# A change to a kernel

A Trainium2 kernel in raw Bass. Each change is traced through the code before it is run; then its result is given, and at the end why.

## The inputs

From the reference program:

~~~python
D_MODEL = 1024
BATCH = 1
SEQ = 512
DEPTH = 2
GRID_W = 64
CTX_LEN = 256
N_MIXERS = 4
KIND_POOL = 0
KIND_CONV = 1
KIND_MLA = 2
KIND_DIFF = 3
ATTN_KINDS = (KIND_MLA, KIND_DIFF)
Q_BLOCK = 128
ROPE_BASE = 10000.0
NORM_EPS = 1e-6
D_FF = 4 * D_MODEL
POOL_WINDOWS = (2, 4, 8, 16)
POOL_GROUP = D_MODEL // len(POOL_WINDOWS)
CONV_WIDTH = 3
MLA_HEADS = D_MODEL // 128
MLA_NOPE = 128
MLA_ROPE = 64
MLA_V = 128
MLA_Q_LORA = 3 * D_MODEL // 8
MLA_KV_LORA = D_MODEL // 4
MLA_SCALE = (MLA_NOPE + MLA_ROPE) ** -0.5
DIFF_HEADS = D_MODEL // 128
DIFF_HEAD_DIM = D_MODEL // (2 * DIFF_HEADS)
DIFF_SCALE = DIFF_HEAD_DIM ** -0.5
kernel_name = "hybrid_interleaved_diffusion_trunk"
_drawn_inputs = setup_inputs
def setup_inputs(seed: int = 0) -> dict:
    key = jax.random.key(seed)
    k = jax.random.split(key, 24)
    def nrm(i, shape, scale):
        return jax.random.normal(k[i], shape, jnp.float32) * scale
    n_pool = len(range(KIND_POOL, DEPTH, N_MIXERS))
    n_conv = len(range(KIND_CONV, DEPTH, N_MIXERS))
    n_mla = len(range(KIND_MLA, DEPTH, N_MIXERS))
    n_diff = len(range(KIND_DIFF, DEPTH, N_MIXERS))
    D = D_MODEL
    return dict(
        x=nrm(0, (BATCH, SEQ, D), 1.0),
        c=nrm(1, (BATCH, D), 1.0),
        ctx=nrm(2, (BATCH, CTX_LEN, D), 1.0),
        c_ctx=nrm(3, (D,), 1.0),
        ada_w=nrm(4, (DEPTH, D, 6 * D), 0.5 * D ** -0.5),
        ada_b=nrm(5, (DEPTH, 6 * D), 0.02),
        norm_g=1.0 + nrm(6, (DEPTH, 4, D), 0.05),
        ffn_w1=nrm(7, (DEPTH, D, D_FF), D ** -0.5),
        ffn_w2=nrm(8, (DEPTH, D_FF, D), D_FF ** -0.5),
        pool_w=nrm(9, (n_pool, len(POOL_WINDOWS), POOL_GROUP, POOL_GROUP), POOL_GROUP ** -0.5),
        pool_scale=1.0 + nrm(10, (n_pool, D), 0.1),
        conv_in_w=nrm(11, (n_conv, D, 3 * D), D ** -0.5),
        conv_w=nrm(12, (n_conv, CONV_WIDTH, D), CONV_WIDTH ** -0.5),
        conv_out_w=nrm(13, (n_conv, D, D), D ** -0.5),
        mla_w_down=nrm(14, (n_mla, D, MLA_Q_LORA + MLA_KV_LORA + MLA_ROPE), D ** -0.5),
        mla_g_q=1.0 + nrm(15, (n_mla, MLA_Q_LORA), 0.05),
        mla_g_kv=1.0 + nrm(16, (n_mla, MLA_KV_LORA), 0.05),
        mla_w_uq=nrm(17, (n_mla, MLA_Q_LORA, MLA_HEADS * (MLA_NOPE + MLA_ROPE)), MLA_Q_LORA ** -0.5),
        mla_w_ukv=nrm(18, (n_mla, MLA_KV_LORA, MLA_HEADS * (MLA_NOPE + MLA_V)), MLA_KV_LORA ** -0.5),
        mla_w_o=nrm(19, (n_mla, MLA_HEADS * MLA_V, D), (MLA_HEADS * MLA_V) ** -0.5),
        diff_w_qkv=nrm(20, (n_diff, D, 3 * D), D ** -0.5),
        diff_lambda=nrm(21, (n_diff, 4, DIFF_HEAD_DIM), 0.1),
        diff_g_subln=1.0 + nrm(22, (n_diff, 2 * DIFF_HEAD_DIM), 0.05),
        diff_w_o=nrm(23, (n_diff, D, D), D ** -0.5),
    )
def setup_inputs(seed=0):
    import zlib
    import numpy as np
    out = dict(_drawn_inputs(seed))
    spreads = {}
    factors = {}
    for name, (base, spread) in spreads.items():
        noise = np.random.default_rng([zlib.crc32(name.encode()), seed]).standard_normal(out[name].shape)
        drawn = base * np.exp(spread * noise) if base else spread * noise
        out[name] = __import__('jax').numpy.asarray(drawn.astype(out[name].dtype))
    for name, factor in factors.items():
        out[name] = (out[name] * factor).astype(out[name].dtype)
    return out
~~~

## The kernel

This version passes the check below. Parts that the changes do not touch are left out, as marked.

~~~python
from contextlib import ExitStack
import concourse.bass as bass
from concourse import mybir
F32 = mybir.dt.float32
F32R = mybir.dt.float32r
ALU = mybir.AluOpType
ACT = mybir.ActivationFunctionType
P = 128
D = 1024
NC = D // P
T = 512
NT = T // P
FF = 4096
EPS = 1e-6
WINDOWS = (2, 4, 8, 16)
GROUP = D // len(WINDOWS)
UK, UN = 4, 512
BANKS = UN // P
QUARTERS = 4
QF = FF // QUARTERS
Q_UNITS = 8
POOL_U = 0
FFN_U = (1, 1 + 4 * Q_UNITS + 16)
CONV_U = 1 + 4 * Q_UNITS
OUT_U = CONV_U + 12
UNITS = FFN_U[1] + 4 * Q_UNITS
RAW_SLOTS = 2
CV_GROUPS = (0, 1, 3, 4)
CV_COLS = (0, 256, 128, 384)
SHIFT_M, SCALE_M, GATE_M, SHIFT_F, SCALE_F, GATE_F = range(6)
FIRST_SEGS = (SCALE_M, SHIFT_M, GATE_M, SCALE_F, SHIFT_F)
LATER_SEGS = 7
ADA_SLOTS = 3
ADA_FIRST = len(FIRST_SEGS) * NC
ADA_DVE = 3 * NC
ADA_Q = 2 * LATER_SEGS
LOOP_Q = QUARTERS - 1
LAST_STEPS = (3, 3, 3, 3, 2, 0, 0, 0)
ADA_ORDER = (*range(2 * NC), *range(ADA_DVE, ADA_DVE + 4), *range(2 * NC, ADA_DVE), *range(ADA_DVE + 4, ADA_FIRST))
Y_SLOTS = 2
ORDER_SLOTS = (0, 1, 2, 5, 6) + tuple(i % 5 if i < 4 * NC else i % 3 for i in range(5, ADA_FIRST))
FIRST_SLOTS = tuple(ORDER_SLOTS[ADA_ORDER.index(a)] for a in range(ADA_FIRST))
V_ADA_B = 0
V_NORM_G = 2 * 6 * NC
V_POOL = V_NORM_G + 2 * 4 * NC
V_CONV = V_POOL + NC
V_C = V_CONV + 3 * NC
V_END = V_C + NC
R_BANK, R2_BANK, Y_BANK, XV_BANK = 6, 5, (0, 7, 7, 7), (1, 4, 4)
ADA_STEPS = (4, 4, 4, 6, 7, 8, 10, 12, 16)
ROW_BANKS = (6, 3)
def trunk(nc, x, c, ada_w, ada_b, norm_g, ffn_w1, ffn_w2, pool_w, pool_scale, conv_in_w, conv_w, conv_out_w, out):
    with ExitStack() as ctx:
        def sb(name, shape, dt=F32):
            return ctx.enter_context(nc.sbuf_tensor(name, shape, dt))
        def sem(name):
            return ctx.enter_context(nc.semaphore(name))
# ... lines 58 to 67 left out
        ada_sum = sb("ada_sum", [P, LATER_SEGS, D])
# ... lines 69 to 73 left out
        silu_t = sb("silu_t", [P, 4, NC])
# ... lines 75 to 79 left out
        ones = sb("ones", [P, P])
# ... lines 81 to 84 left out
        ps = ctx.enter_context(nc.psum_tensor("ps", [P, 8, T], F32))
# ... lines 86 to 89 left out
        diag_x = work[:, 0, 1, :].rearrange("p (j q) -> p j q", j=NT)
        xn_tok = ada_sum[:, 3:7, :]
        h_pool = work[:, :, 2, :]
        x_squares = work[:, :, 2, :]
        bands = sums[:, :, :].rearrange("p a t -> p (a t)").rearrange("p (g t) -> p g t", g=len(WINDOWS))
        ends = [work[:, e, 1, :].rearrange("p (g t) -> p g t", g=len(WINDOWS)) for e in range(2)]
        ada_row = ada_sum[0:1, 3:5, :]
        def ada_slot(a):
            s = FIRST_SLOTS[a]
            if s >= 5:
                return y[:, 2 * s - 6:2 * s - 4, :].rearrange("p a t -> p (a t)")
            return ada_raw[:, s, :] if s < ADA_SLOTS else raw[:, 1, (s - ADA_SLOTS) * D:(s - ADA_SLOTS + 1) * D]
        def ada_value(a):
            return 16 * ORDER_SLOTS[:ADA_ORDER.index(a) + 1].count(FIRST_SLOTS[a])
        flat = ada_sum[:, :, :].rearrange("p s d -> p (s d)")
# ... lines 105 to 109 left out
        ada_in = [sem(f"ada_in{s}") for s in range(max(FIRST_SLOTS) + 1)]
        consts_ready, ident_zero, eps_ready = sem("consts_ready"), sem("ident_zero"), sem("eps_ready")
        vec_turned, vec_ready = sem("vec_turned"), sem("vec_ready")
        exp_ready, silu_step = sem("exp_ready"), sem("silu_step")
        x_turned, x_copied = sem("x_turned"), sem("x_copied")
        w_hi_ready, w_lo_ready, w_lo_by_pool = sem("w_hi_ready"), sem("w_lo_ready"), sem("w_lo_by_pool")
        unit_done, bank_done = sem("unit_done"), sem("bank_done")
        ada_used, ada_cols, mod_step, mod_ready, sums_zero = sem("ada_used"), sem("ada_cols"), sem("mod_step"), sem("mod_ready"), sem("sums_zero")
        bands_step, bands_ready = sem("bands_step"), sem("bands_ready")
        xn_ready, xn_turned, windowed, window_copied = sem("xn_ready"), sem("xn_turned"), sem("windowed"), sem("window_copied")
        ada_rows, row_copied = sem("ada_rows"), sem("row_copied")
        mean_scale = sem("mean_scale")
        pool_mean, pool_h, pool_diff = sem("pool_mean"), sem("pool_h"), sem("pool_diff")
        relu_done, hid_hi, hid_sq, hid_lo = sem("relu_done"), sem("hid_hi"), sem("hid_sq"), sem("hid_lo")
        y_zero, y_sum, pool_gate_ready = sem("y_zero"), sem("y_sum"), sem("pool_gate_ready")
        y_sq, v_ready, v_sq = sem("y_sq"), sem("v_ready"), sem("v_sq")
        yy_added, xv_ready, xv_added, x_sq = sem("yy_added"), sem("xv_ready"), sem("xv_added"), sem("x_sq")
        yy_cols, xv_cols, xx_step, xx_ready = sem("yy_cols"), sem("xv_cols"), sem("xx_step"), sem("xx_ready")
        rms_ready, rcp_ready, diag_ready, bcast_done = sem("rms_ready"), sem("rcp_ready"), sem("diag_ready"), sem("bcast_done")
# ... lines 129 to 136 left out
        def pair(u):
            return (u - 1) // 2
        def unit_wait(eng, first, pairs):
            if first:
                eng.wait_ge(unit_done, pairs + 1)
            else:
                eng.wait_ge(bank_done, NC + BANKS * (pairs + 1))
        def raw_value(u):
            n = 0
            for v in range(u % 2, u + 1, 2):
                n += 32 if CONV_U <= v < OUT_U and (v - CONV_U) // 2 in CV_GROUPS else 16
            return n
        def col(base, chunk):
            return vec[:, base + chunk:base + chunk + 1]
        GATES = ((0, 2), (0, 5), (1, 2), (1, 5))
        INPUTS = ((0, 3), (1, 0), (1, 3))
        VECTORS = ((0, 0, SCALE_M, 0), (1, 0, SHIFT_M, 1),
                   (2, 0, GATE_M, 5),
                   (None, 0, SCALE_F, 2), (None, 0, SHIFT_F, 7),
                   (0, 0, GATE_F, 0),
                   (1, 1, SHIFT_M, 1), (2, 1, SCALE_M, 2), (3, 1, GATE_M, 3),
                   (4, 1, SHIFT_F, 1), (5, 1, SCALE_F, 2), (6, 1, GATE_F, 3))
        AT_BOUNDARY = ((3, 4, None), (6, 7, 8), (9, 10, 11))
        GATE_MADE = (3, 6, 9, 12)
        INPUT_MADE = (5, 8, 11)
        SECOND = (None, CONV_U + 1, FFN_U[1] + 1)
        def add_wait(eng, sem_x, value):
            if isinstance(value, int) and value <= 0:
                return
            eng.wait_ge(sem_x, value)
        def split_wait(eng, u, q=0):
            eng.wait_ge(w_lo_ready, q * Q_UNITS + (u + 1))
        def ada_landed(i, last):
            n = [FIRST_SLOTS.count(s) for s in range(ADA_SLOTS)]
            if last:
                return 16 * (n[i % 3] + (LOOP_Q * LATER_SEGS if i % 3 < 2 else 0) + i // 3 + 1)
            return 16 * (n[i % 2] + i // 2 + 1)
        def last_units(j):
            at = sum(LAST_STEPS[:j])
            return range(at, at + LAST_STEPS[j])
        def raw_cols(slot, cols=slice(0, UN)):
            return raw[:, slot, :].rearrange("p (k n) -> p k n", k=UK)[:, :, cols]
        def w_rows(w):
            return w.rearrange("(k p) n -> p k n", p=P)
        @block.sync
        def _(sp):
            sp.dma_start(vec_rows[0:V_NORM_G, 0, :], ada_b.rearrange("l (r p) -> (l r) p", p=P)).then_inc(vec_in, 16)
            at = 0
            for v, n in ((norm_g.rearrange("l g (r p) -> (l g r) p", p=P), V_POOL - V_NORM_G),
                         (pool_scale.rearrange("l (r p) -> (l r) p", p=P), NC),
                         (conv_w.rearrange("l w (r p) -> (l w r) p", p=P), 3 * NC),
                         (c.rearrange("l (r p) -> (l r) p", p=P), NC)):
                sp.dma_start(vec_rows[at:at + n, 1, :], v).then_inc(vec_in, 16)
                at += n
            for j in range(NT):
                sp.dma_start(x_tok[:, j, :], x[0, j * P:(j + 1) * P, :]).then_inc(x_in[j], 16)
            def load_ada(i):
                a = ADA_ORDER[i]
                if ORDER_SLOTS[i] in ORDER_SLOTS[:i]:
                    before = ADA_ORDER[max(b for b in range(i) if ORDER_SLOTS[b] == ORDER_SLOTS[i])]
                    if before >= ADA_DVE:
                        sp.wait_ge(ada_rows, before - ADA_DVE + 1)
                    else:
                        sp.wait_ge(ada_used, before + 1)
                seg, k = FIRST_SEGS[a // NC], a % NC
                sp.dma_start(ada_slot(a), ada_w[0, k * P:(k + 1) * P, seg * D:(seg + 1) * D]).then_inc(ada_in[FIRST_SLOTS[a]], 16)
            def load_mlp(layer, q, j):
                u = FFN_U[layer] + j
                if u > 1 or not isinstance(q, int):
                    sp.wait_ge(w_lo_ready, q * Q_UNITS + (u - 1))
                if j < 4:
                    src = ffn_w1[layer, (j % 2) * UK * P:(j % 2 + 1) * UK * P,
                                 bass.ds(q * QF + (j // 2) * UN, UN)]
                else:
                    src = ffn_w2[layer, bass.ds(q * QF + (j % 2) * UK * P, UK * P),
                                 (j // 2 - 2) * UN:(j // 2 - 1) * UN]
                sp.dma_start(raw_cols(u % 2), w_rows(src)).then_inc(raw_in[u % 2], 16)
            for a in range(ADA_SLOTS + Y_SLOTS):
                load_ada(a)
            sp.wait_ge(x_turned, NC)
            sp.wait_ge(x_sq, NT)
            sp.wait_ge(xn_ready, NT)
            for a in range(ADA_SLOTS + Y_SLOTS, 2 * NC):
                load_ada(a)
            sp.dma_start(raw[:, 0, :].rearrange("p (g n) -> p g n", g=2 * len(WINDOWS)),
                         pool_w[0].rearrange("g (k p) n -> p (g k) n", p=P)).then_inc(raw_in[0], 16)
            for a in range(2 * NC, 4 * NC + 2):
                load_ada(a)
            sp.wait_ge(ada_rows, max(a for a in ADA_ORDER[:4 * NC] if FIRST_SLOTS[a] >= ADA_SLOTS) - ADA_DVE + 1)
            load_mlp(0, 0, 0)
            for a in range(4 * NC + 2, ADA_FIRST):
                load_ada(a)
            with sp.Fori(0, LOOP_Q) as q:
                for j in range(1, Q_UNITS):
                    load_mlp(0, q, j)
                load_mlp(0, q + 1, 0)
            for j in range(1, Q_UNITS):
                load_mlp(0, LOOP_Q, j)
            for u in range(CONV_U, FFN_U[1]):
                split_wait(sp, u - 2)
                if u < OUT_U:
                    g, kk = (u - CONV_U) // 2, (u - CONV_U) % 2
# ... lines 239 to 244 left out
                    else:
                        n = (g // 3) * UN
                        sp.dma_start(raw_cols(u % 2), w_rows(rows[:, n:n + UN])).then_inc(raw_in[u % 2], 16)
                else:
                    g, kk = (u - OUT_U) // 2, (u - OUT_U) % 2
# ... lines 250 to 254 left out
            for half in range(2):
                for j in range(NT):
                    sp.wait_ge(out_made, half * NT + j + 1)
                    sp.dma_start(out[0, j * P:(j + 1) * P, half * T:(half + 1) * T],
                                 x_tok[:, j, half * T:(half + 1) * T]).then_inc(out_done, 16)
            sp.wait_ge(out_done, 16 * 2 * NT)
        @block.tensor
        def _(pe):
            def multiply(u, q, hi, lo, chunks, need, rows_first=False, cols=None):
                first = (u - 1) % 2 == 0
                banks = [BANKS * (pair(u) % 2) + m for m in range(BANKS)]
                cols = cols or [m * P for m in range(BANKS)]
                split_wait(pe, u, q)
                def products(kk, m):
                    n = kk * UN + cols[m]
                    a, b = w_hi[:, u % 2, n:n + P], w_lo[:, u % 2, n:n + P]
                    o = ps[:, banks[m], :]
                    nc.tensor.matmul(o, a, hi[:, chunks[kk], :], start=first and kk == 0, stop=False)
                    nc.tensor.matmul(o, a, lo[:, chunks[kk], :], start=False, stop=False)
                    return nc.tensor.matmul(o, b, hi[:, chunks[kk], :], start=False, stop=not first and kk == UK - 1)
# ... lines 275 to 289 left out
            def mlp_unit(layer, q, j):
                u = FFN_U[layer] + j
                half = UK * (j % 2)
                chunks = [half + kk for kk in range(UK)]
                if j < 4:
                    multiply(u, q, in_hi, in_lo, chunks,
                             lambda kk, n=NC * (1 + 2 * layer) + half: pe.wait_ge(h_lo, n + kk + 1), rows_first=j == 1)
                else:
                    multiply(u, q, mid_hi, mid_lo, chunks,
                             lambda kk, n=layer * QUARTERS * NC + half: pe.wait_ge(hid_lo, q * NC + (n + kk + 1)))
            def stat_cols(bank, at, src):
                for j in range(NT):
                    mm = nc.tensor.matmul(ps[:, bank, at + j:at + j + 1], src[:, j * P:(j + 1) * P], ones[:, 0:1],
                                          start=True, stop=True)
                return mm
            def broadcast(k):
                pe.wait_ge(diag_ready, k)
                nc.tensor.matmul(ps[:, R_BANK if k % 2 else R2_BANK, :], ones[:, :], diag_y if k % 2 else diag_x,
                                 start=True, stop=True).then_inc(bcast_done, 1)
            def reduce_vector(i):
                s, _, _, bank = VECTORS[i]
                if s is None:
                    pe.wait_ge(row_copied, 2 * (i - 3) + 2)
                    for m in range(NC):
                        mm = nc.tensor.matmul(ps[:, bank, m:m + 1], ada_row[:, i - 3, m * P:(m + 1) * P], ones[0:1, 0:1],
                                              start=True, stop=True)
                    mm.then_inc(ada_cols, 1)
                    return
                pe.wait_ge(ada_used, NC * (i + 1) if i < 3 else ADA_DVE + QUARTERS * ADA_Q)
                for m in range(NC):
                    mm = nc.tensor.matmul(ps[:, bank, m:m + 1], ada_sum[:, s, m * P:(m + 1) * P], ones[:, 0:1],
                                          start=True, stop=True)
                mm.then_inc(ada_cols, 1)
            def ada_unit(a):
                i, k = a // NC - 3, a % NC
                pe.wait_ge(ada_in[FIRST_SLOTS[a]], ada_value(a))
                for half in range(2):
                    mm = nc.tensor.matmul(ps[0:1, ROW_BANKS[i] + half, :], silu_t[:, 3, k:k + 1],
                                          ada_slot(a)[:, half * T:(half + 1) * T], start=k == 0, stop=k == NC - 1)
                mm.then_inc(ada_rows, 1)
            def keep_warm(bank, count):
                for _ in range(count):
                    nc.tensor.matmul(ps[:, bank, 0:P], ones[:, :], ident[:, :], start=True, stop=True)
            def boundary(b):
                if b in (1, 2):
                    if b == 1:
                        pe.wait_ge(y_sum, NC * (QUARTERS - 1) + 4)
                    else:
                        pe.wait_ge(v_ready, NC * b + 4)
                    for i in AT_BOUNDARY[b]:
                        reduce_vector(i)
                    pe.wait_ge(mod_ready, 6 * b - 3 * (b - 1))
                    keep_warm(0, 0)
                pe.wait_ge(v_ready, NC * (b + 1))
                pe.wait_ge(yy_added, (NC - 1) * (b + 1))
                stat_cols(Y_BANK[b], 0, sums[:, 0, :]).then_inc(yy_cols, 1)
                pe.wait_ge(xv_added, (NC - 1) * (b + 1))
                stat_cols(XV_BANK[b], 0, sums[:, 1, :])
                stat_cols(XV_BANK[b], NT, sums[:, 2, :]).then_inc(xv_cols, 1)
                broadcast(2 * b + 1)
                if b == 0:
                    reduce_vector(4)
                else:
                    keep_warm(0, 8)
                broadcast(2 * b + 2)
                keep_warm(0 if b else 3, 8 if b else 8)
            def turn_block(bank, src, half, j):
                for i in range(NC // 2):
                    tr = nc.tensor.transpose(ps[:, bank, i * P:(i + 1) * P], src[:, half * NC // 2 + i, j * P:(j + 1) * P], ident[:, :])
                return tr
            def result():
                pe.wait_ge(y_sum, NC * (2 * QUARTERS - 1) + 4)
                for j in range(NT):
                    turn_block(j, xs, 0, j).then_inc(x_back, 1)
# ... lines 364 to 366 left out
                for half in range(2):
                    for j in range(NT):
# ... lines 369 to 372 left out
                        elif j == Y_BANK[3] - NT:
                            pe.wait_ge(rms_ready, 8)
                        turn_block(NT + j, y, half, j).then_inc(out_turned, 1)
            pe.wait_ge(consts_ready, 2)
            pe.wait_ge(vec_in, 16 * 5)
# ... lines 378 to 390 left out
            for n in range(NC):
# ... lines 392 to 394 left out
                for j in range(NT):
# ... lines 396 to 401 left out
                    for i, (src, table) in enumerate(parts):
                        mm = nc.tensor.matmul(ps[:, 6 + n % 2, j * P:(j + 1) * P], xn_tok[:, src, n * P:(n + 1) * P], table,
                                              start=i == 0, stop=i == len(parts) - 1)
                mm.then_inc(windowed, 1)
                if n == 5:
                    pe.wait_ge(x_copied, NC)
                    reduce_vector(0)
            def turn_xn(n):
                if n >= 2:
                    pe.wait_ge(pool_h, n - 1)
                for j in range(NT):
                    tr = nc.tensor.transpose(ps[:, 3 + n % 2, j * P:(j + 1) * P], xn_tok[:, j, n * P:(n + 1) * P], ident[:, :])
                tr.then_inc(xn_turned, 1)
            turn_xn(0)
            turn_xn(1)
            reduce_vector(1)
            pe.wait_ge(window_copied, NC)
            ada_unit(ADA_DVE)
            turn_xn(2)
            ada_unit(ADA_DVE + 1)
            turn_xn(3)
            ada_unit(ADA_DVE + 2)
            ada_unit(ADA_DVE + 3)
            pe.wait_ge(w_lo_ready, 1)
            for n in range(NC):
                if n < 2:
                    turn_xn(2 * n + 4)
                    turn_xn(2 * n + 5)
                if n == 3:
# ... lines 431 to 434 left out
                for kk in range(2):
                    pe.wait_ge(h_lo, 2 * g + kk + 1)
                    at = (2 * g + kk) * GROUP + (n % 2) * P
                    a, b = w_hi[:, 0, at:at + P], w_lo[:, 0, at:at + P]
                    nc.tensor.matmul(bank, a, in_hi[:, 2 * g + kk, :], start=kk == 0, stop=False)
                    nc.tensor.matmul(bank, a, in_lo[:, 2 * g + kk, :], start=False, stop=False)
                    mm = nc.tensor.matmul(bank, b, in_hi[:, 2 * g + kk, :], start=False, stop=kk == 1)
                mm.then_inc(bank_done, 1)
                for a in range(ADA_STEPS[n], ADA_STEPS[n + 1]):
                    ada_unit(ADA_DVE + a)
                if n == NC - 1:
                    reduce_vector(3)
            boundary(0)
            with pe.Fori(0, LOOP_Q) as q:
                for j in range(Q_UNITS):
                    mlp_unit(0, q, j)
            for j in range(Q_UNITS):
                if j == 6:
# ... lines 453 to 471 left out
        def _(act):
            def split_hi(u, q=0):
                raw_at = raw_value(u + Q_UNITS * q) if isinstance(q, int) else q * (16 * Q_UNITS // 2) + raw_value(u)
                act.wait_ge(raw_in[u % 2], raw_at)
                if u == 2:
                    act.wait_ge(bank_done, NC)
                elif u > 2:
                    unit_wait(act, (u - 3) % 2 == 0, q * (Q_UNITS // 2) + pair(u - 2))
                nc.scalar.activation(w_hi[:, u % 2, :], raw[:, u % 2, :], ACT.Copy).then_inc(w_hi_ready, 1)
            def finish(b, n, src):
                layer, g = GATES[b]
                if n >= 3:
                    act.wait_ge(xv_added if b < 3 else yy_added, (NC - 1) * b + n - 2)
                to = sums if n == 0 else work[:, n % 2]
                if b == 0:
                    nc.scalar.activation(to[:, 0, :], src, ACT.Square, scale=col(V_POOL, n)).then_inc(y_sq, 1)
                    act.wait_ge(pool_gate_ready, 1)
                    gate = pool_gate[:, n:n + 1]
                else:
                    nc.scalar.activation(to[:, 0, :], src, ACT.Square).then_inc(y_sq, 1)
                    act.wait_ge(y_sq, NC * b + n + 1)
                    act.wait_ge(mod_ready, GATE_MADE[b])
                    gate = mod[:, layer, g, n:n + 1]
                nc.scalar.activation(y[:, n, :], src, ACT.Copy, scale=gate).then_inc(v_ready, 1)
                if b < 3:
                    act.wait_ge(v_ready, NC * b + n + 1)
                    nc.scalar.activation(to[:, 2, :], y[:, n, :], ACT.Square).then_inc(v_sq, 1)
            def root(k):
                if k % 2:
                    act.wait_ge(yy_cols, k // 2 + 1)
                    to, src = rms_y, ps[:, Y_BANK[k // 2], 0:NT]
                else:
                    if k == 0:
                        act.wait_ge(x_sq, NT)
                    else:
                        act.wait_ge(xx_ready, k // 2)
                    to, src = rms_x, xx[:, :]
                nc.scalar.activation(to[:, 0, :], src, ACT.Sqrt, bias=eps[:, 0:1], scale=1.0 / D).then_inc(rms_ready, 1)
            def load_ada(q, units, slots):
                for i in units:
                    act.wait_ge(ada_used, q * ADA_Q + ADA_DVE + (i + 1 - slots if i >= slots else 0))
                    seg, kk = i % LATER_SEGS, i // LATER_SEGS
                    rows = bass.ds(q * 2 * P + kk * P, P)
                    src = (ada_w[0, rows, GATE_F * D:(GATE_F + 1) * D] if seg == 0 else
                           ada_w[1, rows, (seg - 1) * D:seg * D])
                    act.dma_start(ada_raw[:, i % slots, :], src).then_inc(ada_in[i % slots], 16)
            def hidden(layer, q, j):
                for m in range(BANKS):
                    n = BANKS * (j // 2) + m
                    i = layer * QUARTERS * NC + n
                    act.wait_ge(bank_done, q * (BANKS * Q_UNITS // 2) + (NC + BANKS * pair(FFN_U[layer] + j) + m + 1))
                    if i >= 2:
                        act.wait_ge(hid_lo, q * NC + (i - 1))
                    nc.scalar.activation(relu[:, n % 2, :], ps[:, BANKS * (j // 2) + m, :], ACT.Relu).then_inc(relu_done, 1)
                    act.wait_ge(relu_done, q * NC + (i + 1))
                    nc.scalar.activation(mid_hi[:, n, :], relu[:, n % 2, :], ACT.Square).then_inc(hid_hi, 1)
            def mlp_quarter(layer, q, last=False):
                b = 1 + 2 * layer
                for j in range(Q_UNITS):
                    u = FFN_U[layer] + j
                    if last and layer == 0 and j == 0:
                        load_ada(q, (2,), 3)
                    if j == 3:
                        hidden(layer, q, j)
                    if last and j == 7:
                        for n in range(4, NC):
                            act.wait_ge(y_sum, NC * (QUARTERS * (layer + 1) - 1) + n + 1)
                            finish(b, n, y[:, n, :])
                    elif not (last and u + Q_UNITS * q + 2 >= UNITS):
                        split_hi(u + 2, q)
                    if j == 1:
                        hidden(layer, q, j)
                    if last and j == 5:
                        for n in range(4):
                            act.wait_ge(y_sum, NC * (QUARTERS * (layer + 1) - 1) + n + 1)
                            finish(b, n, y[:, n, :])
                    if layer == 0:
                        if last and j < Q_UNITS - 1:
                            load_ada(q, last_units(j + 1), 3)
                        elif not last and j + 1 < LATER_SEGS:
                            load_ada(q, (2 * j + 2, 2 * j + 3), 2)
                        elif not last and j + 1 == Q_UNITS:
                            load_ada(q + 1, (0, 1), 2)
            def boundary(b):
                root(2 * b + 1)
                if b == 0:
                    copy_row(1)
                else:
                    split_hi(SECOND[b])
                root(2 * b + 2)
                layer, a = INPUTS[b]
                act.wait_ge(mod_ready, INPUT_MADE[b])
                for n in range(NC):
                    act.wait_ge(h_norm, NC * b + n + 1)
                    nc.scalar.activation(y[:, n, :], y[:, n, :], ACT.Identity, bias=mod[:, layer, a + 1, n:n + 1],
                                         scale=mod[:, layer, a, n:n + 1]).then_inc(h_full, 1)
                    act.wait_ge(h_full, NC * b + n + 1)
                    nc.scalar.activation(in_hi[:, n, :], y[:, n, :], ACT.Copy).then_inc(h_hi, 1)
                    if b == 0 and n == 1:
                        split_hi(2)
            def copy_row(i):
                act.wait_ge(ada_rows, NC * (i + 1))
                for half in range(2):
                    nc.scalar.activation(ada_row[:, i, half * T:(half + 1) * T], ps[0:1, ROW_BANKS[i] + half, :],
                                         ACT.Copy).then_inc(row_copied, 1)
            act.wait_ge(vec_turned, 1)
            nc.scalar.activation(vec[:, :], ps[:, 5, 0:V_END], ACT.Copy).then_inc(vec_ready, 1)
            act.wait_ge(vec_ready, 1)
            nc.scalar.activation(silu_t[:, 0, :], vec[:, V_C:V_END], ACT.Exp, scale=-1.0).then_inc(exp_ready, 1)
            act.wait_ge(eps_ready, 1)
            for j in range(NT):
# ... lines 583 to 590 left out
            for n in range(NC):
                act.wait_ge(windowed, n + 1)
                if n == NC - 2 * Y_SLOTS:
                    act.wait_ge(ada_used, ADA_SLOTS + Y_SLOTS)
                nc.scalar.activation(y[:, n, :], ps[:, 6 + n % 2, :], ACT.Copy).then_inc(window_copied, 1)
            split_hi(POOL_U)
# ... lines 597 to 609 left out
                    n = i - 1
                    act.wait_ge(pool_diff, i)
                    nc.scalar.activation(in_hi[:, n, :], y[:, n, :], ACT.Copy).then_inc(h_hi, 1)
            for i in range(NC):
                act.wait_ge(bank_done, i + 1)
                finish(0, i, ps[:, i % 3, :])
                if i == 5:
                    copy_row(0)
                    split_hi(1)
            boundary(0)
            act.wait_ge(ada_rows, 2 * NC)
            load_ada(0, (0, 1), 2)
            with act.Fori(0, LOOP_Q) as q:
                mlp_quarter(0, q)
            mlp_quarter(0, LOOP_Q, last=True)
            boundary(1)
            for g in range(6):
# ... lines 627 to 656 left out
            for half in range(2):
                for j in range(NT):
                    act.wait_ge(x_back, half * NT + j + 1)
                    nc.scalar.activation(x_tok[:, j, half * T:(half + 1) * T], ps[:, j, :], ACT.Copy).then_inc(x_back_copied, 1)
                if half == 0:
                    root(7)
        @block.vector
        def _(dve):
            def split_lo(u, q=0):
                dve.wait_ge(w_hi_ready, q * Q_UNITS + (u + 1))
                nc.vector.tensor_tensor(w_lo[:, u % 2, :], raw[:, u % 2, :], w_hi[:, u % 2, :].bitcast(F32), ALU.subtract).then_inc(w_lo_ready, 1)
            def first_ada(a):
                s, k = a // NC, a % NC
                dve.wait_ge(ada_in[FIRST_SLOTS[a]], ada_value(a))
                if k:
                    dve.wait_ge(ada_used, a)
                    nc.vector.scalar_tensor_tensor(out=ada_sum[:, s, :], in0=ada_slot(a), scalar=silu_t[:, 3, k:k + 1],
                                                   in1=ada_sum[:, s, :], op0=ALU.mult, op1=ALU.add).then_inc(ada_used, 1)
                else:
                    nc.vector.tensor_scalar(ada_sum[:, s, :], ada_slot(a), silu_t[:, 3, 0:1], None, ALU.mult).then_inc(ada_used, 1)
            def later_ada(q, units, last):
                dve.wait_ge(sums_zero, 1)
                for i in units:
                    slots = 3 if last else 2
                    dve.wait_ge(ada_in[i % slots], (0 if last else q * (16 * LATER_SEGS)) + ada_landed(i, last))
                    dve.wait_ge(ada_used, q * ADA_Q + (ADA_DVE + i - LATER_SEGS + 1))
                    k, s = q * 2 + i // LATER_SEGS, i % LATER_SEGS
                    nc.vector.scalar_tensor_tensor(out=ada_sum[:, s, :], in0=ada_raw[:, i % slots, :], scalar=silu_t[:, 3, bass.ds(k, 1)],
                                                   in1=ada_sum[:, s, :], op0=ALU.mult, op1=ALU.add).then_inc(ada_used, 1)
# ... lines 686 to 703 left out
            def reciprocal_rms(k):
                rms, diag = (rms_y, diag_y) if k % 2 else (rms_x, diag_x)
                dve.wait_ge(rms_ready, k + 1)
                nc.vector.reciprocal(rms[:, 1, :], rms[:, 0, :]).then_inc(rcp_ready, 1)
                dve.wait_ge(rcp_ready, k + 1)
                if k in (0, 7):
                    return
                for j in range(NT):
                    op = nc.vector.tensor_scalar(diag[:, j, :], ident[:, :], rms[:, 1, j:j + 1], None, ALU.mult)
                op.then_inc(diag_ready, 1)
            def add_squares(n, ready, value, before):
                dve.wait_ge(ready, value)
                add_wait(dve, yy_added, before)
                nc.vector.tensor_tensor(sums[:, 0, :], sums[:, 0, :], work[:, n % 2, 0, :], ALU.add).then_inc(yy_added, 1)
            def finish(b, n):
                if n >= 1:
                    add_squares(n, y_sq, NC * b + n + 1, (NC - 1) * b + n - 1)
                if b == 3:
                    return
                to = sums if n == 0 else work[:, n % 2]
                dve.wait_ge(v_ready, NC * b + n + 1)
                nc.vector.tensor_tensor(to[:, 1, :], xs[:, n, :], y[:, n, :], ALU.mult).then_inc(xv_ready, 1)
                if n >= 1:
                    dve.wait_ge(v_sq, NC * b + n + 1)
                    dve.wait_ge(xv_ready, NC * b + n + 1)
                    add_wait(dve, xv_added, (NC - 1) * b + n - 1)
                    nc.vector.tensor_tensor(sums[:, 1:3, :], sums[:, 1:3, :], work[:, n % 2, 1:3, :], ALU.add).then_inc(xv_added, 1)
# ... lines 731 to 743 left out
            def boundary(b):
                first, second, third = AT_BOUNDARY[b]
                if b > 0:
                    make_mod(first)
                    make_mod(second)
                    make_mod(third)
                reciprocal_rms(2 * b + 1)
                new_xx(b)
                reciprocal_rms(2 * b + 2)
                if b == 0:
                    make_mod(first)
                dve.wait_ge(bcast_done, 2 * b + 1)
                def normed(n):
                    nc.vector.tensor_tensor(y[:, n, :], y[:, n, :], ps[:, R_BANK, :], ALU.mult).then_inc(y_norm, 1)
                def low(n):
                    dve.wait_ge(h_hi, NC * (b + 1) + n + 1)
                    nc.vector.tensor_tensor(in_lo[:, n, :], y[:, n, :], in_hi[:, n, :].bitcast(F32), ALU.subtract).then_inc(h_lo, 1)
                normed(0)
                for n in range(NC):
                    dve.wait_ge(y_norm, NC * b + n + 1)
                    nc.vector.tensor_tensor(xs[:, n, :], xs[:, n, :], y[:, n, :], ALU.add).then_inc(x_new, 1)
                    if n + 1 < NC:
                        normed(n + 1)
                    if n == 0:
                        dve.wait_ge(bcast_done, 2 * b + 2)
                    dve.wait_ge(x_new, NC * b + n + 1)
                    nc.vector.tensor_tensor(y[:, n, :], xs[:, n, :], ps[:, R2_BANK, :], ALU.mult).then_inc(h_norm, 1)
                    if b == 0 and n == 0:
                        make_mod(second)
                    if n > 0:
                        low(n - 1)
                    if n in ((0, 6) if b == 0 else (4,)):
                        dve.wait_ge(w_lo_by_pool, b + 1 + (b > 0 or n == 6))
                        nc.vector.tensor_copy(note[:, 1:2], note[:, 0:1]).then_inc(w_lo_ready, 1)
                low(NC - 1)
            def result():
                reciprocal_rms(7)
                for half in range(2):
                    for j in range(NT):
                        dve.wait_ge(out_turned, half * NT + j + 1)
                        dve.wait_ge(x_back_copied, half * NT + j + 1)
                        rows = x_tok[:, j, half * T:(half + 1) * T]
                        nc.vector.scalar_tensor_tensor(out=rows, in0=ps[:, NT + j, :], scalar=rms_y[:, 1, j:j + 1], in1=rows, op0=ALU.mult, op1=ALU.add).then_inc(out_made, 1)
            def hidden(layer, q, j):
                for m in range(BANKS):
                    n = BANKS * (j // 2) + m
                    i = layer * QUARTERS * NC + n
                    dve.wait_ge(hid_hi, q * NC + (i + 1))
                    nc.vector.tensor_tensor(relu[:, n % 2, :], relu[:, n % 2, :], relu[:, n % 2, :], ALU.mult).then_inc(hid_sq, 1)
                    dve.wait_ge(hid_sq, q * NC + (i + 1))
                    nc.vector.tensor_tensor(mid_lo[:, n, :], relu[:, n % 2, :], mid_hi[:, n, :].bitcast(F32), ALU.subtract).then_inc(hid_lo, 1)
            def mlp_quarter(layer, q, last=False):
                b = 1 + 2 * layer
                for j in range(Q_UNITS):
                    u = FFN_U[layer] + j
                    if j == 3:
                        hidden(layer, q, j)
                    if j in (5, 7):
                        dve.wait_ge(y_zero, layer + 1)
                        for m in range(BANKS):
                            n = BANKS * (j // 2 - 2) + m
                            dve.wait_ge(bank_done, q * (BANKS * Q_UNITS // 2) + (NC + BANKS * pair(u) + m + 1))
                            nc.vector.tensor_tensor(y[:, n, :], y[:, n, :], ps[:, BANKS * (j // 2 - 2) + m, :], ALU.add).then_inc(y_sum, 1)
                            if last and n > 4:
                                finish(b, n - 1)
                    if last and j == 7:
                        finish(b, NC - 1)
                    elif not (last and u + Q_UNITS * q + 2 >= UNITS):
                        split_lo(u + 2, q)
                    if j == 1:
                        hidden(layer, q, j)
                    if last and j == 5:
                        if layer == 0:
                            make_mod(5)
                        for n in range(4):
                            finish(b, n)
                    if layer == 0:
                        if last and LAST_STEPS[j]:
                            later_ada(q, last_units(j), True)
                        elif not last and j < LATER_SEGS:
                            later_ada(q, (2 * j, 2 * j + 1), False)
# ... lines 825 to 904 left out
        def _(pool):
            nc.gpsimd.memset(ident[:, :], 0.0).then_inc(ident_zero, 1)
            nc.gpsimd.memset(ones[:, :], 1.0).then_inc(consts_ready, 1)
            pool.wait_ge(ident_zero, 1)
            nc.gpsimd.affine_select(out=ident[:, :], in_=ident[:, :], compare_op=ALU.not_equal, fill=1.0, base=0,
                                    pattern=[[-1, P]], channel_multiplier=1).then_inc(consts_ready, 1)
            nc.gpsimd.memset(eps[:, :], EPS).then_inc(eps_ready, 1)
            steps = [0]
            def step(op):
                steps[0] += 1
                op.then_inc(bands_step, 1)
                pool.wait_ge(bands_step, steps[0])
            def split_lo(u):
                pool.wait_ge(w_hi_ready, u + 1)
                nc.gpsimd.tensor_tensor(w_lo[:, u % 2, :], raw[:, u % 2, :], w_hi[:, u % 2, :].bitcast(F32), ALU.subtract).then_inc(w_lo_by_pool, 1)
            step(nc.gpsimd.memset(sums[:, :, :], 1.0))
            for g, w in enumerate(WINDOWS):
# ... lines 922 to 930 left out
            step(op)
            for g, w in enumerate(WINDOWS):
                half = w // 2
                for e, t, n in [(0, t, t + half) for t in range(half)] + [(1, P - half + 1 + r, w - 1 - r) for r in range(half - 1)]:
                    op = nc.gpsimd.tensor_scalar(ends[e][:, g, t:t + 1], bands[:, g, P + t:P + t + 1], w / n, None, ALU.mult)
            op.then_inc(bands_ready, 1)
            split_lo(1)
            split_lo(2)
            pool.wait_ge(ada_cols, len(FIRST_SEGS))
            nc.gpsimd.memset(ada_sum[:, :, :], 0.0).then_inc(sums_zero, 1)
            pool.wait_ge(h_lo, 2 * NC)
            nc.gpsimd.memset(y[:, :, :], 0.0).then_inc(y_zero, 1)
            pool.wait_ge(ada_cols, 8)
            nc.gpsimd.memset(cu[:, :, 0:1], 0.0)
            nc.gpsimd.memset(cu[:, :, T + 1:T + 2], 0.0).then_inc(cu_pad, 1)
            split_lo(SECOND[1])
            split_lo(SECOND[2])
            pool.wait_ge(h_lo, 4 * NC)
            nc.gpsimd.memset(y[:, :, :], 0.0).then_inc(y_zero, 1)
_INS = ['x', 'c', 'ada_w', 'ada_b', 'norm_g', 'ffn_w1', 'ffn_w2', 'pool_w', 'pool_scale', 'conv_in_w', 'conv_w', 'conv_out_w']
def kernel(**inputs):
# ... lines 952 to 957 left out
    for name in _INS:
        a = _np.ascontiguousarray(inputs[name])
        arrays[f"in_{name}_dram"] = a
        args.append(nc.dram_tensor(f"in_{name}_dram", a.shape, _mybir.dt.from_np(a.dtype), kind="ExternalInput").ap())
    args.append(nc.dram_tensor("out_dram", (1, T, D), _mybir.dt.float32, kind="ExternalOutput").ap())
# ... lines 963 to 966 left out
~~~

## The check

Each version is built for the chip and then run in the instruction-level simulator with its race detector on. The run must end, and the outputs must be finite and agree with the reference within bounds. A version can fail by a data race, a semaphore race, a deadlock, NaN or inf, wrong values, a read of memory that it has not written, or a refusal by the build. The simulator fills memory that was never written with NaN and refuses most reads of bytes that still belong to an earlier tile.

## Change 1, to the kernel above

~~~diff
--- before.py
+++ after.py
@@ -33,12 +33,15 @@
 ADA_SLOTS = 3
 ADA_FIRST = len(FIRST_SEGS) * NC
 ADA_DVE = 3 * NC
+ADA_POOL = 4 * NC
 ADA_Q = 2 * LATER_SEGS
 LOOP_Q = QUARTERS - 1
 LAST_STEPS = (3, 3, 3, 3, 2, 0, 0, 0)
-ADA_ORDER = (*range(2 * NC), *range(ADA_DVE, ADA_DVE + 4), *range(2 * NC, ADA_DVE), *range(ADA_DVE + 4, ADA_FIRST))
+ADA_ORDER = (*range(2 * NC), 24, 25, 16, 17, 26, 18, 19, 27, 20, 21, 28, 22, 23, 29, 32, 33, 30, 34, 35, 31, *range(36, ADA_FIRST))
 Y_SLOTS = 2
-ORDER_SLOTS = (0, 1, 2, 5, 6) + tuple(i % 5 if i < 4 * NC else i % 3 for i in range(5, ADA_FIRST))
+_OTHERS = [a for a in ADA_ORDER[2 * NC:] if not ADA_DVE <= a < ADA_POOL]
+ORDER_SLOTS = (0, 1, 2, 5, 6) + tuple(i % 5 for i in range(5, 2 * NC)) + tuple(
+    3 + a % 2 if ADA_DVE <= a < ADA_POOL else (_OTHERS.index(a) + 1) % 3 for a in ADA_ORDER[2 * NC:])
 FIRST_SLOTS = tuple(ORDER_SLOTS[ADA_ORDER.index(a)] for a in range(ADA_FIRST))
 V_ADA_B = 0
 V_NORM_G = 2 * 6 * NC
@@ -47,8 +50,8 @@
 V_C = V_CONV + 3 * NC
 V_END = V_C + NC
 R_BANK, R2_BANK, Y_BANK, XV_BANK = 6, 5, (0, 7, 7, 7), (1, 4, 4)
-ADA_STEPS = (4, 4, 4, 6, 7, 8, 10, 12, 16)
-ROW_BANKS = (6, 3)
+ADA_STEPS = (0, 0, 0, 0, 2, 4, 5, 6, 8)
+ROW_BANK = 6
 def trunk(nc, x, c, ada_w, ada_b, norm_g, ffn_w1, ffn_w2, pool_w, pool_scale, conv_in_w, conv_w, conv_out_w, out):
     with ExitStack() as ctx:
         def sb(name, shape, dt=F32):
@@ -93,7 +96,7 @@
         x_squares = work[:, :, 2, :]
         bands = sums[:, :, :].rearrange("p a t -> p (a t)").rearrange("p (g t) -> p g t", g=len(WINDOWS))
         ends = [work[:, e, 1, :].rearrange("p (g t) -> p g t", g=len(WINDOWS)) for e in range(2)]
-        ada_row = ada_sum[0:1, 3:5, :]
+        ada_row = ada_sum[0:1, 3, :]
         def ada_slot(a):
             s = FIRST_SLOTS[a]
             if s >= 5:
@@ -117,6 +120,7 @@
         ada_used, ada_cols, mod_step, mod_ready, sums_zero = sem("ada_used"), sem("ada_cols"), sem("mod_step"), sem("mod_ready"), sem("sums_zero")
         bands_step, bands_ready = sem("bands_step"), sem("bands_ready")
         xn_ready, xn_turned, windowed, window_copied = sem("xn_ready"), sem("xn_turned"), sem("windowed"), sem("window_copied")
+        ada_scaled, ada_by_pool = sem("ada_scaled"), sem("ada_by_pool")
         ada_rows, row_copied = sem("ada_rows"), sem("row_copied")
         mean_scale = sem("mean_scale")
         pool_mean, pool_h, pool_diff = sem("pool_mean"), sem("pool_h"), sem("pool_diff")
@@ -152,7 +156,7 @@
         INPUTS = ((0, 3), (1, 0), (1, 3))
         VECTORS = ((0, 0, SCALE_M, 0), (1, 0, SHIFT_M, 1),
                    (2, 0, GATE_M, 5),
-                   (None, 0, SCALE_F, 2), (None, 0, SHIFT_F, 7),
+                   (1, 0, SCALE_F, 3), (None, 0, SHIFT_F, 7),
                    (0, 0, GATE_F, 0),
                    (1, 1, SHIFT_M, 1), (2, 1, SCALE_M, 2), (3, 1, GATE_M, 3),
                    (4, 1, SHIFT_F, 1), (5, 1, SCALE_F, 2), (6, 1, GATE_F, 3))
@@ -194,8 +198,10 @@
                 a = ADA_ORDER[i]
                 if ORDER_SLOTS[i] in ORDER_SLOTS[:i]:
                     before = ADA_ORDER[max(b for b in range(i) if ORDER_SLOTS[b] == ORDER_SLOTS[i])]
-                    if before >= ADA_DVE:
-                        sp.wait_ge(ada_rows, before - ADA_DVE + 1)
+                    if before >= ADA_POOL:
+                        sp.wait_ge(ada_rows, before - ADA_POOL + 1)
+                    elif before >= ADA_DVE:
+                        sp.wait_ge(ada_by_pool, before - ADA_DVE + 1)
                     else:
                         sp.wait_ge(ada_used, before + 1)
                 seg, k = FIRST_SEGS[a // NC], a % NC
@@ -220,12 +226,10 @@
                 load_ada(a)
             sp.dma_start(raw[:, 0, :].rearrange("p (g n) -> p g n", g=2 * len(WINDOWS)),
                          pool_w[0].rearrange("g (k p) n -> p (g k) n", p=P)).then_inc(raw_in[0], 16)
-            for a in range(2 * NC, 4 * NC + 2):
+            for a in range(2 * NC, ADA_FIRST):
                 load_ada(a)
-            sp.wait_ge(ada_rows, max(a for a in ADA_ORDER[:4 * NC] if FIRST_SLOTS[a] >= ADA_SLOTS) - ADA_DVE + 1)
+            sp.wait_ge(ada_by_pool, NC)
             load_mlp(0, 0, 0)
-            for a in range(4 * NC + 2, ADA_FIRST):
-                load_ada(a)
             with sp.Fori(0, LOOP_Q) as q:
                 for j in range(1, Q_UNITS):
                     load_mlp(0, q, j)
@@ -309,22 +313,25 @@
             def reduce_vector(i):
                 s, _, _, bank = VECTORS[i]
                 if s is None:
-                    pe.wait_ge(row_copied, 2 * (i - 3) + 2)
+                    pe.wait_ge(row_copied, 2)
                     for m in range(NC):
-                        mm = nc.tensor.matmul(ps[:, bank, m:m + 1], ada_row[:, i - 3, m * P:(m + 1) * P], ones[0:1, 0:1],
+                        mm = nc.tensor.matmul(ps[:, bank, m:m + 1], ada_row[:, m * P:(m + 1) * P], ones[0:1, 0:1],
                                               start=True, stop=True)
                     mm.then_inc(ada_cols, 1)
                     return
-                pe.wait_ge(ada_used, NC * (i + 1) if i < 3 else ADA_DVE + QUARTERS * ADA_Q)
+                if i == 3:
+                    pe.wait_ge(ada_by_pool, NC)
+                else:
+                    pe.wait_ge(ada_used, NC * (i + 1) if i < 3 else ADA_DVE + QUARTERS * ADA_Q)
                 for m in range(NC):
                     mm = nc.tensor.matmul(ps[:, bank, m:m + 1], ada_sum[:, s, m * P:(m + 1) * P], ones[:, 0:1],
                                           start=True, stop=True)
                 mm.then_inc(ada_cols, 1)
             def ada_unit(a):
-                i, k = a // NC - 3, a % NC
+                k = a % NC
                 pe.wait_ge(ada_in[FIRST_SLOTS[a]], ada_value(a))
                 for half in range(2):
-                    mm = nc.tensor.matmul(ps[0:1, ROW_BANKS[i] + half, :], silu_t[:, 3, k:k + 1],
+                    mm = nc.tensor.matmul(ps[0:1, ROW_BANK + half, :], silu_t[:, 3, k:k + 1],
                                           ada_slot(a)[:, half * T:(half + 1) * T], start=k == 0, stop=k == NC - 1)
                 mm.then_inc(ada_rows, 1)
             def keep_warm(bank, count):
@@ -346,13 +353,14 @@
                 pe.wait_ge(xv_added, (NC - 1) * (b + 1))
                 stat_cols(XV_BANK[b], 0, sums[:, 1, :])
                 stat_cols(XV_BANK[b], NT, sums[:, 2, :]).then_inc(xv_cols, 1)
+                if b == 0:
+                    reduce_vector(3)
+                    reduce_vector(4)
                 broadcast(2 * b + 1)
-                if b == 0:
-                    reduce_vector(4)
-                else:
+                if b > 0:
                     keep_warm(0, 8)
                 broadcast(2 * b + 2)
-                keep_warm(0 if b else 3, 8 if b else 8)
+                keep_warm(0 if b else 2, 8 if b else 8)
             def turn_block(bank, src, half, j):
                 for i in range(NC // 2):
                     tr = nc.tensor.transpose(ps[:, bank, i * P:(i + 1) * P], src[:, half * NC // 2 + i, j * P:(j + 1) * P], ident[:, :])
@@ -416,12 +424,8 @@
             turn_xn(1)
             reduce_vector(1)
             pe.wait_ge(window_copied, NC)
-            ada_unit(ADA_DVE)
             turn_xn(2)
-            ada_unit(ADA_DVE + 1)
             turn_xn(3)
-            ada_unit(ADA_DVE + 2)
-            ada_unit(ADA_DVE + 3)
             pe.wait_ge(w_lo_ready, 1)
             for n in range(NC):
                 if n < 2:
@@ -441,9 +445,7 @@
                     mm = nc.tensor.matmul(bank, b, in_hi[:, 2 * g + kk, :], start=False, stop=kk == 1)
                 mm.then_inc(bank_done, 1)
                 for a in range(ADA_STEPS[n], ADA_STEPS[n + 1]):
-                    ada_unit(ADA_DVE + a)
-                if n == NC - 1:
-                    reduce_vector(3)
+                    ada_unit(ADA_POOL + a)
             boundary(0)
             with pe.Fori(0, LOOP_Q) as q:
                 for j in range(Q_UNITS):
@@ -555,7 +557,7 @@
             def boundary(b):
                 root(2 * b + 1)
                 if b == 0:
-                    copy_row(1)
+                    copy_row()
                 else:
                     split_hi(SECOND[b])
                 root(2 * b + 2)
@@ -569,10 +571,10 @@
                     nc.scalar.activation(in_hi[:, n, :], y[:, n, :], ACT.Copy).then_inc(h_hi, 1)
                     if b == 0 and n == 1:
                         split_hi(2)
-            def copy_row(i):
-                act.wait_ge(ada_rows, NC * (i + 1))
+            def copy_row():
+                act.wait_ge(ada_rows, NC)
                 for half in range(2):
-                    nc.scalar.activation(ada_row[:, i, half * T:(half + 1) * T], ps[0:1, ROW_BANKS[i] + half, :],
+                    nc.scalar.activation(ada_row[:, half * T:(half + 1) * T], ps[0:1, ROW_BANK + half, :],
                                          ACT.Copy).then_inc(row_copied, 1)
             act.wait_ge(vec_turned, 1)
             nc.scalar.activation(vec[:, :], ps[:, 5, 0:V_END], ACT.Copy).then_inc(vec_ready, 1)
@@ -613,11 +615,10 @@
             for i in range(NC):
                 act.wait_ge(bank_done, i + 1)
                 finish(0, i, ps[:, i % 3, :])
-                if i == 5:
-                    copy_row(0)
+                if i == 6:
                     split_hi(1)
             boundary(0)
-            act.wait_ge(ada_rows, 2 * NC)
+            act.wait_ge(ada_rows, NC)
             load_ada(0, (0, 1), 2)
             with act.Fori(0, LOOP_Q) as q:
                 mlp_quarter(0, q)
@@ -934,6 +935,18 @@
                 for e, t, n in [(0, t, t + half) for t in range(half)] + [(1, P - half + 1 + r, w - 1 - r) for r in range(half - 1)]:
                     op = nc.gpsimd.tensor_scalar(ends[e][:, g, t:t + 1], bands[:, g, P + t:P + t + 1], w / n, None, ALU.mult)
             op.then_inc(bands_ready, 1)
+            pool.wait_ge(silu_step, 3)
+            pool.wait_ge(ada_cols, 2)
+            for a in range(ADA_DVE, ADA_POOL):
+                k = a % NC
+                pool.wait_ge(ada_in[FIRST_SLOTS[a]], ada_value(a))
+                if k == 0:
+                    nc.gpsimd.tensor_scalar(ada_sum[:, 1, :], ada_slot(a), silu_t[:, 3, 0:1], None, ALU.mult).then_inc(ada_by_pool, 1)
+                    continue
+                nc.gpsimd.tensor_scalar(ada_slot(a), ada_slot(a), silu_t[:, 3, k:k + 1], None, ALU.mult).then_inc(ada_scaled, 1)
+                pool.wait_ge(ada_scaled, k)
+                pool.wait_ge(ada_by_pool, k)
+                nc.gpsimd.tensor_tensor(ada_sum[:, 1, :], ada_sum[:, 1, :], ada_slot(a), ALU.add).then_inc(ada_by_pool, 1)
             split_lo(1)
             split_lo(2)
             pool.wait_ge(ada_cols, len(FIRST_SEGS))
~~~

### Trace

1. Hunks in order.
 - Constants: new `ADA_POOL = 32`, a new `ADA_ORDER` and `ORDER_SLOTS`, `ADA_STEPS` ending at 8, and a single `ROW_BANK = 6` (banks 6 and 7).
 - `ada_row` shrinks to `ada_sum[0:1, 3, :]`. Semaphores `ada_scaled` and `ada_by_pool` are added.
 - `VECTORS[3]` becomes `(1, 0, SCALE_F, 3)`.
 - SP: `load_ada` gets a third reuse wait. All loads come before `load_mlp(0, 0, 0)`, which waits `ada_by_pool` 8.
 - PE: `reduce_vector(3)` waits `ada_by_pool` and moves into `boundary(0)` with `reduce_vector(4)`. `ada_unit` covers 32..39, four early units are removed, and `keep_warm` uses bank 2.
 - ACT: one `copy_row()`, `split_hi(1)` at i == 6, and a wait on `ada_rows` 8.
 - Pool: a loop over a = 24..31 writes `ada_sum[:, 1, :]` and scales the raw slots in place.

2. Order and slots. The order is 0..15, then 24,25,16,17,26,18,19,27,20,21,28,22,23,29,32,33,30,34,35,31, then 36..39. That is 16 + 20 + 4 = 40, each value once. The first 16 slots are 0,1,2,5,6,0,1,2,3,4,0,1,2,3,4,0. `_OTHERS` has 16 members: 16→1, 17→2, 18→0, 19→1, 20→2, 21→0, 22→1, 23→2, 32→0, 33→1, 34→2, 35→0, 36→1, 37→2, 38→0, 39→1. The Pool units alternate: 24→3, 25→4, up to 31→4. Inside every slot each owner consumes in load order, so `ada_value` counts match.

3. Are the slot reuses guarded?
 - 24 in slot 3 follows 13: `ada_used` 14. 25 follows 14: `ada_used` 15. 16 follows 11, 17 follows 12, and 18 follows 15.
 - 26 follows 24: `before - ADA_DVE + 1` = 1, and `ada_by_pool` 1 comes from the k == 0 `tensor_scalar`, the only reader of slot 3 for a = 24.
 - 27 follows 25: `ada_by_pool` 2, posted by the add that reads the scaled slot. 31 follows 29: 6.
 - 35 follows 32: `ada_rows` 1. 36 follows 33: 2. 37: 3. 38: 4. 39 follows 36: 5.
 Each wait covers the last reader.

4. Pool loop. At k = 0 it writes `ada_sum[:, 1, :]` after `ada_cols` 2. `reduce_vector(1)` is the second to increment that semaphore and the last reader of the old row 1, and it waited `ada_used` 16. At k = 1 it scales slot 4, then waits `ada_scaled` 1 and `ada_by_pool` 1 before the add. At k = 4 it waits `ada_scaled` 4 and `ada_by_pool` 4. At k = 7 it waits 7 and 7, and the add posts 8. The Trainium skill's GPSIMD reference warns that consecutive Pool instructions are no barrier between cores; here every dependent pair has a semaphore wait anyway. All operands are in SBUF, and the scalar is a [P, 1] fp32 column.

5. Is `silu_t[:, 3]` ready on Pool? The steps that post `silu_step` are left out. `ada_cols` 2 follows `ada_used` 16, whose DVE instructions already read that row, so the data is ordered. Whether the count reaches 3 is unseen. Row 0 is the exponential, signalled by `exp_ready`, which leaves rows 1, 2 and 3 to make, consistent with three steps.

6. Can SP, DVE, Pool and PE lock one another? Load 26 needs Pool's first result, which needs PE's `reduce_vector(1)`, which needs a = 0..15, all issued earlier. So 18 depends on PE only as far as that reduction. In the old order 17 (position 21, slot 1, after 24) waited `ada_rows` 1, a later PE point, so the new DVE dependence on PE is weaker. Thereafter 27 needs Pool 2, 28 needs 3, 29 needs 4, 30 needs 5; 20..23 need `ada_used` 18..21; 32 and 33 need 22 and 23; 34 needs 24. None of these waits is on a semaphore that PE posts; what DVE itself waits for between these units is left out. 35 needs `ada_rows` 1, posted after PE n = 3, whose unit 32 is already loaded. Then 31 loads and Pool reaches 8.

7. PE steps. `ADA_STEPS` gives units 32, 33 after n = 3; 34, 35 after n = 4; 36 after n = 5; 37 after n = 6; 38, 39 after n = 7. Load 39 waits `ada_rows` 5, available after n = 5. `load_mlp(0, 0, 0)` follows. ACT blocks in `split_hi(1)` only after `finish(0, 6)`, which needs `bank_done` 7, and by then `ada_rows` 5 was posted. No cycle there. `raw_value(1)` is 16, met by that one MLP load.

8. Raw slot 1. Slots 3 and 4 are the two halves of `raw[:, 1, :]`. The MLP load overwrites them after `ada_by_pool` 8, past Pool's last read and in-place write. The DVE readers of 13 and 14 were waited for before 24 and 25. Pool's `split_lo(1)` now sits behind the loop but needs `w_hi_ready` 2 as before; DVE waits `w_lo_by_pool` 1 at boundary n = 0, so it is late at worst.

9. PSUM rows. Banks 6 and 7 held window products; PE waits `window_copied` 8 before any `ada_unit`. The printed pool-phase writers use 3/4 (`turn_xn`) and, by `finish(0, i, ps[:, i % 3, :])`, banks 0..2; `VECTORS[2]` uses 5. So nothing printed clears the open group in 6/7, k = 0 starting it and k = 7 ending it. The n == 3 lines are left out.

10. Boundary 0. PE posts `yy_cols` and `xv_cols`, then `reduce_vector(3)` waits Pool 8 and writes bank 3. Are the readers of `turn_xn(6)` in bank 3 done? PE's last `h_lo` wait is 8, which comes after all eight channel results made from those turned blocks; some producer lines are left out. `reduce_vector(4)` waits `row_copied` 2. ACT reaches `copy_row` once `root(1)` sees `yy_cols` 1, already posted, and `ada_rows` 8 is posted. Both row banks are thus read before PE writes bank 7, and before `broadcast(1)` writes bank 6. No wait loop, since ACT needs nothing from the broadcast.

11. `ada_row` shares bytes with `xn_tok[:, 0]`. The last transposes of it come at n < 2 on PE, long before `yy_cols`, and PE matmuls complete in order by the Trainium skill's TensorE page. Row 1, written by Pool, is outside `ada_sum[:, 3:7]`. The memset of `ada_sum` waits `ada_cols` 5, after both reductions.

12. `keep_warm(2)` against readers: `finish(0, 5)` read bank 2, and PE waited `v_ready` 8. SCALE_F sits in bank 3 now, so `make_mod(3)` on DVE does not share a bank with the warm matmuls. `mlp_unit` later overwrites bank 3, after `h_lo` 9, which needs `h_full`, which needs `mod_ready` 5 and hence `make_mod(3)`. The body of `make_mod` is left out; only the bank entry changed for it.

13. Later ADA loads. ACT waits `ada_rows` 8, so 37, 38, 39 have been read from slots 2, 0, 1. `ada_used` still ends at 24 because DVE keeps a = 0..23. `ada_landed` computes its base from `FIRST_SLOTS.count`, so the new counts follow automatically: slot 0 holds 0,5,10,15,18,21,32,35,38, nine loads, and the base is 144.

14. Weighing. Nothing printed gives a race, cycle or wrong value. The riskiest new access is Pool's write of `ada_sum[:, 1, :]`, closed by `pool.wait_ge(ada_cols, 2)` before it and `pe.wait_ge(ada_by_pool, NC)` after it. The remaining risk is unseen: the top value of `silu_step`, and the left-out DVE order. The forecast is a pass.

Verdict before the run: it passes the check (chance of passing: 88 in 100).

### Result

The version passed the check.

## Why change 1 passed

A near version failed with a data race:

~~~text
PsumBankConflict: PSUM bank conflict (core 0): PE WRITE(ps) and the earlier Activation READ(ps) both use PSUM bank 6, partitions 0-31, and nothing orders them: the earlier instruction is Activation instruction #75 and engine PE is only synchronized with Activation instructions through #74.
Prior Instruction I-3224 : ACT Activation wait:S[ada_rows]>=8 out=[dt.float32@ada_sum_set+3072:[[7168, 1], [1, 512]]] in=[dt.float32@ps_set+3072:[[4096, 1], [1, 512]], 0, 1, 0] func=ActivationFunctionType.Copy  update:S[row_copied]++1
[cut]
~~~

From that version to this one:

~~~diff
--- before.py
+++ after.py
@@ -356,11 +356,10 @@
                 if b == 0:
                     reduce_vector(3)
+                    reduce_vector(4)
                 broadcast(2 * b + 1)
-                if b == 0:
-                    reduce_vector(4)
-                else:
+                if b > 0:
                     keep_warm(0, 8)
                 broadcast(2 * b + 2)
-                keep_warm(0 if b else 3, 8 if b else 8)
+                keep_warm(0 if b else 2, 8 if b else 8)
             def turn_block(bank, src, half, j):
                 for i in range(NC // 2):
~~~

`broadcast(2 * b + 1)` at b = 0 writes `R_BANK` = 6, the bank where the SHIFT_F row accumulates and from which ACT's `copy_row()` reads. `broadcast(1)` itself waits only `diag_ready` 1. That chain runs through `root(1)` and DVE's `reciprocal_rms(1)`, and `root(1)` precedes `copy_row()` on ACT, so it does not cover the copy.

This version puts `reduce_vector(4)` first. Its `pe.wait_ge(row_copied, 2)` covers both halves of the copy, so banks 6 and 7 are read before PE writes either.

The near version had `reduce_vector(4)` after the broadcast. Its message names ACT #75, a Copy that waits `ada_rows` >= 8, reads `ps` and updates `row_copied`, against a PE write of bank 6, with PE synchronized through #74 only. The message does not name the PE instruction; it is likely `broadcast(1)`. The rule that unordered use of one bank and quadrant by two engines is a conflict comes from the message, and the Trainium skill's PSUM page agrees.

The same hunk moves `keep_warm` from bank 3 to bank 2. With `VECTORS[3]` in bank 3, the old target could overwrite SCALE_F before `make_mod(3)` reads it; no run shows that (not run).

On a chip. No chip run of this version is shown, and a pass in the simulator leaves that open.

The trace in hindsight. The forecast was right. Step 10 decided it: `reduce_vector(4)` waits `row_copied` 2, so both row banks are read "before `broadcast(1)` writes bank 6". That is exactly the order the near version lacked. Step 12 closed the bank 3 and bank 2 swap. Step 14 ranked Pool's write of `ada_sum[:, 1, :]` as the riskiest access instead of this one. Step 5 guessed the top of `silu_step`, and steps 9, 10 and 12 leaned in part on left-out lines; the pass shows that the wait for 3 is met and that the checker found no conflict in those lines.

To carry over. When a wait is moved past a write of a reused PSUM bank, check which wait on the writing engine covers the last reader of that bank: a wait reached through an earlier instruction of the reading engine does not cover the later one.
